# A change to a kernel

A Trainium2 kernel in Tile. Each change is traced through the code before it is run; then its result is given, and at the end why.

## The inputs

From the reference program:

~~~python
D_MODEL = 1024
BATCH = 1
SEQ = 256
DEPTH = 2
GRID_W = 64
CTX_LEN = 256
CHUNK = 128
A_GROUP_DIM = 128
A_GROUPS = D_MODEL // A_GROUP_DIM
D_A = A_GROUPS * A_GROUP_DIM
R_HEADS = 4
R_QK_DIM = D_MODEL // 8
R_V_DIM = D_MODEL // 4
D_RQK = R_HEADS * R_QK_DIM
D_RV = R_HEADS * R_V_DIM
D_IN = 2 * D_A + 2 * D_RQK + 2 * D_RV + 2 * D_MODEL
KV_START = 2 * D_A + D_RQK
KV_END = KV_START + D_RQK + D_RV
ROPE_BASE = 10000.0
MOE_GROUPS = 4
EXPERTS_PER_GROUP = 8
N_EXPERTS = MOE_GROUPS * EXPERTS_PER_GROUP
TOP_K = 2
EXPERT_FF = D_MODEL // 2
MOE_BLOCK = 128
EPS = 1e-6
kernel_name = 'hybrid_sgu_retention_hmoe_dit'
_drawn_inputs = setup_inputs
def setup_inputs(seed: int = 0) -> dict:
    key = jax.random.key(seed)
    ks = jax.random.split(key, 24)
    f32 = jnp.float32
    d = D_MODEL
    def nrm(k, shape, s):
        return jax.random.normal(k, shape, f32) * s
    base_logit = jnp.log(2.0 ** (5.0 + jnp.arange(R_HEADS, dtype=f32)) - 1.0)
    return {
        'x': nrm(ks[0], (BATCH, SEQ, d), 1.0),
        'c': nrm(ks[1], (BATCH, d), 1.0),
        'ctx': nrm(ks[2], (BATCH, CTX_LEN, d), 1.0),
        'c_ctx': nrm(ks[3], (d,), 1.0),
        'w_ada': nrm(ks[4], (DEPTH, d, 6 * d), 0.5 * d ** -0.5),
        'b_ada': nrm(ks[5], (DEPTH, 6 * d), 0.02),
        'g_mix': 1.0 + nrm(ks[6], (DEPTH, d), 0.02),
        'g_ffn': 1.0 + nrm(ks[7], (DEPTH, d), 0.02),
        'w_in': nrm(ks[8], (DEPTH, d, D_IN), d ** -0.5),
        'w_s': nrm(ks[9], (DEPTH, A_GROUPS, CHUNK, CHUNK), CHUNK ** -0.5),
        'b_s': 1.0 + nrm(ks[10], (DEPTH, A_GROUPS, CHUNK), 0.02),
        'g_sgu': 1.0 + nrm(ks[11], (DEPTH, D_A), 0.02),
        'decay_logit': base_logit + nrm(ks[12], (DEPTH, 2, R_HEADS), 0.1),
        'w_pa': nrm(ks[13], (DEPTH, D_A, d), D_A ** -0.5),
        'w_pb': nrm(ks[14], (DEPTH, D_RV, d), D_RV ** -0.5),
        'w_out': nrm(ks[15], (DEPTH, d, d), d ** -0.5),
        'w_group': nrm(ks[16], (DEPTH, d, MOE_GROUPS), d ** -0.5),
        'b_group': nrm(ks[17], (DEPTH, MOE_GROUPS), 0.01),
        'w_erouter': nrm(ks[18], (DEPTH, d, N_EXPERTS), d ** -0.5),
        'b_erouter': nrm(ks[19], (DEPTH, N_EXPERTS), 0.01),
        'w1': nrm(ks[20], (DEPTH, N_EXPERTS, d, EXPERT_FF), d ** -0.5),
        'w3': nrm(ks[21], (DEPTH, N_EXPERTS, d, EXPERT_FF), d ** -0.5),
        'w2': nrm(ks[22], (DEPTH, N_EXPERTS, EXPERT_FF, d), EXPERT_FF ** -0.5),
        'g_final': 1.0 + nrm(ks[23], (d,), 0.02),
    }
def setup_inputs(seed=0):
    import zlib
    import numpy as np
    out = dict(_drawn_inputs(seed))
    spreads = {}
    factors = {'g_mix': 4.774,
     'g_ffn': 3.173,
     'b_s': 5.356,
     'g_sgu': 8.0,
     'b_group': 8.0,
     'b_erouter': 6.847,
     'g_final': 2.905}
    for name, (base, spread) in spreads.items():
        noise = np.random.default_rng([zlib.crc32(name.encode()), seed]).standard_normal(out[name].shape)
        drawn = base * np.exp(spread * noise) if base else spread * noise
        out[name] = jnp.asarray(drawn.astype(out[name].dtype))
    for name, factor in factors.items():
        out[name] = (out[name] * factor).astype(out[name].dtype)
    return out
~~~

## The kernel

This version passes the check below. Parts that the changes do not touch are left out, as marked.

~~~python
import math
from contextlib import ExitStack
import numpy as np
import concourse.bass as bass
import concourse.tile as tile
from concourse import mybir
from concourse.masks import make_identity
from concourse._compat import with_exitstack
F32 = mybir.dt.float32
F32R = mybir.dt.float32r
BF16 = mybir.dt.bfloat16
I32 = mybir.dt.int32
# ... lines 13 to 17 left out
P = 128
D = 1024
KD = D // P
NX = 256
NTOK = 512
# ... lines 23 to 26 left out
EXPERTS = 32
# ... lines 28 to 32 left out
EPS = 1e-6
# ... lines 34 to 49 left out
):
    nc = tc.nc
    depth = w_in.shape[0]
    V, S, G, T = nc.vector, nc.scalar, nc.gpsimd, nc.tensor
    const = ctx.enter_context(tc.tile_pool(name="const", bufs=1))
# ... lines 55 to 59 left out
    ps = ctx.enter_context(tc.tile_pool(name="ps", bufs=8, space=PSUM))
    dr = ctx.enter_context(tc.tile_pool(name="dr", bufs=1, space=DRAM))
    ctx.enter_context(tc.manual_schedule(engines={mybir.EngineType.PE, mybir.EngineType.SP}))
# ... lines 63 to 66 left out
    def bank():
        return ps.tile([P, 512], F32, tag="mm", name=nm("mm"))
    def t2t(shape=(P, 512), dt=F32):
        return t2.tile(list(shape), dt, tag="t2", name=nm("t2"))
    def a4t(shape=(P, D), dt=F32):
        return a4.tile(list(shape), dt, tag="a4", name=nm("a4"))
    def u4t(shape=(P, D), dt=F32):
        return u4.tile(list(shape), dt, tag="u4", name=nm("u4"))
    def small(shape, dt=F32, tag=None, bufs=2):
        return sm.tile(list(shape), dt, tag=tag, name=nm(tag), bufs=bufs)
# ... lines 77 to 80 left out
    crow = t2t((2 * KD, P))
    grow = t2t((4 * KD, P))
    xs = []
    for t in range(4):
        xt = u4t()
        src = x_d[0, t * P:(t + 1) * P] if t < 2 else ctx_d[0, (t - 2) * P:(t - 1) * P]
        nc.sync.dma_start(xt, src)
        xs.append(xt)
        if t == 0:
            nc.sync.dma_start(crow[0:KD], c_d.rearrange("o (k p) -> (o k) p", p=P))
        elif t == 1:
# ... lines 92 to 94 left out
    ident = const.tile([P, P], F32, name="ident")
    make_identity(nc, ident)
    iota = const.tile([P, P], F32, name="iota")
    G.iota(iota, pattern=[[1, P]], base=0, channel_multiplier=0, allow_small_or_imprecise_dtypes=True)
    after_p = t2t((P, P))
    G.iota(after_p, pattern=[[1, P]], base=0, channel_multiplier=-1, allow_small_or_imprecise_dtypes=True)
    upper = const.tile([P, P], BF16, name="upper")
    V.tensor_scalar(out=upper, in0=after_p, scalar1=0.0, scalar2=None, op0=ALU.is_gt)
# ... lines 103 to 109 left out
    ada_d = [dr.tile([2, 6 * D], F32, name=f"ada{l}") for l in range(depth)]
    dec = const.tile([P, 16], F32, name="dec")
    ENG3 = {mybir.EngineType.DVE, mybir.EngineType.Activation, mybir.EngineType.Pool}
    start = ExitStack()
    start.enter_context(tc.manual_schedule(engines=ENG3))
    S.activation(first_silu, mhalf, AF.Silu)
    cst = const.tile([P, KD, 2], F32, name="cst")
    cst32 = u4t((P, KD, 32))
    V.memset(cst32, 0.0)
    gcol = const.tile([P, 4, KD], F32, name="gcol")
    biases = [t2t((P, 256)) for _ in range(2)]
    for b in biases:
        G.memset(b, 0.0)
    def rows_turned():
        S.activation(crow, crow, AF.Silu)
        tp = bank()
        T.transpose(tp[:, 0:2 * KD], crow, ident[0:2 * KD, 0:2 * KD])
        V.tensor_copy(cst32[:, :, 0:2], tp[:, 0:2 * KD].rearrange("p (i k) -> p k i", i=2))
        V.tensor_copy(cst, cst32[:, :, 0:2])
        tp = bank()
        T.transpose(tp[:, 0:4 * KD], grow, ident[0:4 * KD, 0:4 * KD])
# ... lines 131 to 134 left out
    def log_decay():
        lt = t2t((P, 3, 16))
        ax, yy, acc = lt[:, 0], lt[:, 1], lt[:, 2]
        V.tensor_scalar(out=ax, in0=dec, scalar1=-1.0, scalar2=None, op0=ALU.mult)
        V.tensor_tensor(out=ax, in0=ax, in1=dec, op=ALU.min)
        S.activation(yy, ax, AF.Exp)
        V.tensor_scalar(out=ax, in0=yy, scalar1=2.0, scalar2=None, op0=ALU.add)
        V.reciprocal(ax, ax)
        V.tensor_tensor(out=yy, in0=yy, in1=ax, op=ALU.mult)
        V.tensor_tensor(out=ax, in0=yy, in1=yy, op=ALU.mult)
# ... lines 145 to 148 left out
        V.tensor_tensor(out=acc, in0=acc, in1=yy, op=ALU.mult)
        V.tensor_scalar(out=ax, in0=dec, scalar1=0.0, scalar2=None, op0=ALU.min)
        V.scalar_tensor_tensor(out=lgf, in0=acc, scalar=-2.0, in1=ax, op0=ALU.mult, op1=ALU.add)
        V.tensor_scalar(out=lgs[:, 0], in0=lg[:, :, 1], scalar1=-1.0, scalar2=None, op0=ALU.mult)
        V.tensor_scalar(out=lgs[:, 1], in0=lg[:, :, 0], scalar1=float(NX), scalar2=None, op0=ALU.mult)
        V.tensor_scalar(out=lgs[:, 2], in0=lg[:, :, 1], scalar1=float(NX), scalar2=None, op0=ALU.mult)
    def rsqrt(dst, src):
        n = src.shape[-1]
        G.tensor_tensor(out=dst, in0=src, in1=mhalf[:, 0:n], op=ALU.pow)
    def rms_of(ss):
        V.tensor_scalar(out=ss, in0=ss, scalar1=1.0 / D, scalar2=EPS, op0=ALU.mult, op1=ALU.add)
        rs = small([P, 1], tag="rs", bufs=4)
        rsqrt(rs, ss)
        return rs
    def rms_scale(xt):
        junk = t2t((P, D), BF16)
        ss = small([P, 1], tag="ss", bufs=4)
        S.activation(junk, xt, AF.Square, accum_out=ss)
        return rms_of(ss)
    low_by = [V]
    def split_w(raw, shape=(P, 4, 256), view=None):
# ... lines 170 to 172 left out
        S.activation(hi, rv, AF.Copy)
        low_by[0].tensor_tensor(out=lo, in0=rv, in1=hi.bitcast(F32), op=ALU.subtract)
        return hi, lo
    between = ExitStack()
# ... lines 177 to 182 left out
            deferred.pop(0)[1]()
        if background and ticks[0] % (2 if layer[0] else 8):
            background.pop(0)()
    def defer(n, fn):
        deferred.append((ticks[0] + n, fn))
        deferred.sort(key=lambda d: d[0])
# ... lines 189 to 194 stand in the diff
        nc.sync.dma_start(raw, src[kh * 512:(kh + 1) * 512, c0:c0 + 256].rearrange("(k p) n -> p k n", p=P))
        return (lambda: split_w(raw)) if later else split_w(raw)
    def piece_qk(l, h, kh):
        raw = wp.tile([P, 4, 2, P], F32, tag="raw", name=nm("raw"))
        for i, c0 in enumerate((Q0, K0)):
            nc.sync.dma_start(raw[:, :, i], w_in[l, kh * 512:(kh + 1) * 512, c0 + h * DK:c0 + (h + 1) * DK].rearrange("(k p) n -> p k n", p=P))
        hi, lo = split_w(raw, (P, 8, 2, 64), raw.rearrange("p k i (f e) -> p (k i) e f", e=2))
        return (hi.rearrange("p (k i) e f -> p k (i e f)", i=2), lo.rearrange("p (k i) e f -> p k (i e f)", i=2))
    def mm3(out, sh, sl, mh, ml, first, last):
        T.matmul(out, lhsT=sh, rhs=mh, start=first, stop=False)
        T.matmul(out, lhsT=sh, rhs=ml, start=False, stop=False)
        return T.matmul(out, lhsT=sl, rhs=mh, start=False, stop=last)
    coming, ready, taken, layer, units = [], [], [0], [0], []
    def pump(n):
        l = layer[0]
        for _ in range(n):
            j = len(units)
            if j == EXPERTS * 12:
# ... lines 213 to 217 left out
            if 8 <= j < 8 + AHEAD[l] or (tag == "a4" and j < EXPERTS * 12 - 36):
                tl = a4t((P, 2, 512))
            elif tag and tag != "a4" and j < EXPERTS * 12 - 12:
                tl = wp.tile([P, 2, 512], F32, tag=tag, name=nm(tag))
            else:
                tl = u4t((P, 2, 512))
# ... lines 224 to 229 left out
            units.append(tl)
    def fill(n):
        while len(ready) < n and coming:
            ready.append(coming.pop(0)())
    def take():
        fill(3)
        taken[0] += 1
        pump(PRE[layer[0]][0].get(taken[0] - 1, 0))
        return ready.pop(0)
    def feat_major(jobs):
        os_ = [bank() for _ in jobs]
        for kh in range(2):
            wt = take()
            for o, (f, act, t0, t1) in zip(os_, jobs):
                for k in range(4):
                    ah, al = act[kh * 4 + k]
                    i = mm3(o[:, 0:t1 - t0], wt[0][:, k, f * P:(f + 1) * P], wt[1][:, k, f * P:(f + 1) * P],
                            ah[:, t0:t1], al[:, t0:t1], kh == 0 and k == 0, kh == 1 and k == 3)
            tick()
        return os_, i
    def tok_half(jobs, os_, kh, alone=False, between=None):
        wt = take()
        for o, (act, t0) in zip(os_, jobs):
            for k in range(4):
                ah, al = act[kh * 4 + k]
                i = mm3(o, ah[:, t0:t0 + P], al[:, t0:t0 + P], wt[0][:, k], wt[1][:, k], (kh == 0 or alone) and k == 0, (kh == 1 or alone) and k == 3)
            if between:
                between()
        return i
    def tok_major(jobs):
        os_ = [bank()[:, 0:256] for _ in jobs]
# ... lines 261 to 264 left out
    def split_act(dst_hi, dst_lo, src, eng=None):
        S.activation(dst_hi, src, AF.Copy)
        (eng or G).tensor_tensor(out=dst_lo, in0=src, in1=dst_hi.bitcast(F32), op=ALU.subtract)
    def ada_bias(l, v):
        b = t2t((P, 256))
        G.memset(b, 0.0)
        nc.sync.dma_start(b[0:P:32, :], b_ada[l, v * D:(v + 1) * D].rearrange("(j n) -> j n", j=4))
        return b
    raws, nexts = [], []
    def ada_raw(l, v, k, alloc=u4t):
        raw = alloc((P, 4, 256))
        nc.sync.dma_start(raw, w_ada[l, k * P:(k + 1) * P, v * D:(v + 1) * D].rearrange("p (j n) -> p j n", j=4))
        return raw
    HALF = D // 2
    def ada_first_bias(c):
        b = biases[c]
        for i in range(2):
            for v in range(2):
                nc.sync.dma_start(b[64 * v + i:64 * v + 64:32, :],
                                  b_ada[0, v * D + c * HALF:v * D + (c + 1) * HALF].rearrange("(j n) -> j n", j=2))
    def ada_first(c):
        o = bank()
        units_ = []
        def load():
            k = len(units_)
            raw = u4t((P, 2, HALF))
            nc.sync.dma_start(raw, w_ada[0, k * P:(k + 1) * P, 0:2 * D].rearrange("p (v n) -> p v n", v=2)[:, :, c * HALF:(c + 1) * HALF])
            units_.append(raw)
        def step(k):
            for v in range(2):
                for j in range(2):
                    g = 32 * (2 * v + j)
                    T.matmul(o[g:g + 32, 0:256], lhsT=cst32[:, k, :], rhs=units_[k][:, v, j * 256:(j + 1) * 256], start=(k == 0),
                             stop=(k == KD - 1), tile_position=(0, g))
        def finish(b):
            r = t2t((P, 256))
            V.tensor_tensor(out=r, in0=o[:, 0:256], in1=b, op=ALU.add)
            o2 = bank()
            for c_ in range(2):
                T.transpose(o2[:, c_ * P:(c_ + 1) * P], r[:, c_ * P:(c_ + 1) * P], ident)
# ... lines 305 to 391 left out
        for hh in range(2):
# ... lines 393 to 421 left out
    def plan(l):
        va_order = [(pc, kh) for pc in range(4) for kh in range(2)]
        if l == 0:
            va_order.sort(key=lambda a: (a[0] >= HEAD, a[1] if a[0] < HEAD else a[0], a[0] if a[0] < HEAD else a[1]))
        for kh, src, cols in ([(kh, w_in, VA0 + pc * 256) for pc, kh in va_order]
                              + [(kh, w_in, U0 + pc * 256) for pc in range(4) for kh in range(2)]
                              + [(kh, w, c0 + pc * 256) for pc in range(4) for w, c0 in ((w_in, GA0), (w_pa, 0)) for kh in range(2)]):
            coming.append(lambda kh=kh, src=src, cols=cols: piece(src[l], cols, kh))
        for h in range(HEADS):
            coming.extend([lambda kh=kh, h=h: piece_qk(l, h, kh) for kh in range(2)])
            coming.extend([lambda kh=kh, c=c: piece(w_in[l], c, kh) for c in (V0 + h * DV, GR0 + h * DV) for kh in range(2)])
        coming.extend([lambda kh=kh, c=c: piece(w_in[l], GB0 + c * 256, kh) for c in range(4) for kh in range(2)])
        coming.extend([lambda kh=kh, c=c: piece(w_pb[l], c * 256, kh) for c in range(4) for kh in range(2)])
        coming.extend([lambda kh=kh, c=c: out_piece(l, c, kh) for c in range(4) for kh in range(2)])
    plan(0)
    for l in range(depth):
        last = l == depth - 1
        layer[0], taken[0] = l, 0
        units.clear()
        nt = 2 if last else 4
# ... lines 442 to 444 left out
        def normed(ts):
            r = []
            for t in ts:
                rs = rms_scale(xs[t])
                xx = xs[t]
# ... lines 450 to 487 left out
                        (G if w[2] == "G" else V).tensor_tensor(out=lo_, in0=h, in1=hi.bitcast(F32), op=ALU.subtract)
        if not last:
            xx = normed(range(2))
# ... lines 491 to 591 left out
        for pc in range(4):
# ... lines 593 to 599 left out
            else:
                os_, _ = tok_major(tj)
# ... lines 602 to 609 left out
        V.tensor_scalar(out=vr[:, 0:nt], in0=mv[:, 0:nt, 1], scalar1=EPS, scalar2=None, op0=ALU.add)
# ... lines 611 to 623 left out
        for pc in range(4):
            os_, _ = feat_major(fj)
# ... lines 626 to 645 left out
        for pc in range(4):
# ... lines 647 to 650 left out
            os_, _ = feat_major(fj)
# ... lines 652 to 656 left out
            os_, _ = feat_major([(f, yT, 0, nq) for f in range(2)])
# ... lines 658 to 665 left out
        for h in range(HEADS):
# ... lines 667 to 675 left out
            os_, _ = feat_major(qkj)
# ... lines 677 to 709 left out
            def values(scs=scs, yb=yb, vh=vh, vl=vl, gr=gr):
                st = small([P, 4, 6], tag="ost")
                mv = small([P, 4, 2], tag="omv")
                rs = small([P, 4], tag="ors")
# ... lines 714 to 737 left out
            os_, _ = tok_major(kvj)
# ... lines 739 to 741 left out
            os_, _ = tok_major(tj)
# ... lines 743 to 758 left out
        for _ in range(ns):
# ... lines 760 to 762 left out
        routing = ExitStack()
        routing.enter_context(tc.manual_schedule(engines=ENG3))
# ... lines 765 to 775 left out
        res = []
        for t in range(nt):
            if l == 0:
                rt = u4t()
# ... lines 780 to 782 left out
            res.append(rt)
        split = nt == 4
        h2 = [u4t() for _ in range(nt)]
# ... lines 786 to 788 left out
        oh = small([P, 4, 2, EXPERTS], tag="oh", bufs=1)
        ohs = small([P, 4, EXPERTS], BF16, tag="ohs", bufs=1)
# ... lines 791 to 793 left out
        def residual(pc, ts, os_, ms):
            cs = slice(pc * 256, (pc + 1) * 256)
            for t, o in zip(ts, os_):
                V.tensor_tensor(out=o, in0=o, in1=ms[t // 2][:, 0], op=ALU.mult)
            for t, o in zip(ts, os_):
                V.tensor_tensor(out=res[t][:, cs], in0=res[t][:, cs], in1=o, op=ALU.add)
            for t, o in zip(ts, os_):
                (G if pc < 3 else V).tensor_tensor(out=h2[t][:, cs], in0=res[t][:, cs], in1=ms[t // 2][:, 1], op=ALU.mult)
            for t, o in zip(ts, os_):
                S.activation(o, res[t][:, cs], AF.Square, accum_out=ssq[:, t, pc:pc + 1])
        def turned(pc, ts):
            o = bank()
            for j, t in enumerate(ts):
                for f in range(2):
                    T.transpose(o[:, (2 * j + f) * P:(2 * j + f + 1) * P], h2[t][:, pc * 256 + f * P:pc * 256 + (f + 1) * P], ident)
            r = t2t()
            n = 2 * len(ts) * P
            S.activation(r[:, 0:n], o[:, 0:n], AF.Copy)
            return r
        def logits(pc, ts, r, o):
            for j, t in enumerate(ts):
                for f in range(2):
                    T.matmul(o[:, t * 36:(t + 1) * 36], lhsT=r[:, (2 * j + f) * P:(2 * j + f + 1) * P], rhs=wr[:, 2 * pc + f],
                             start=(f == 0), stop=(f == 1))
        def route_piece(pc):
            rs_ = [turned(pc, (2 * i, 2 * i + 1)) for i in range(ns)]
            def rest():
                o = bank()
# ... lines 822 to 829 left out
        for pc in range(3):
            os_, _ = tok_major([(mT[t // 2], t % 2 * P) for t in range(nt)])
# ... lines 832 to 834 left out
        wts = [take() for _ in range(2)]
        sh2 = []
        for i in range(ns):
            tl = u4t()
            nc.sync.dma_start(tl, ada_d[l][i, 3 * D:4 * D].partition_broadcast(P))
            sh2.append(tl)
        pump(PRE[l][1])
        def out_tile(t, amid=None):
            o = bank()
# ... lines 844 to 851 left out
        def final(t):
            V.tensor_reduce(out=rs4[:, t:t + 1], in_=ssq[:, t], axis=X, op=ALU.add)
            V.tensor_scalar(out=rs4[:, t:t + 1], in0=rs4[:, t:t + 1], scalar1=1.0 / D, scalar2=EPS, op0=ALU.mult, op1=ALU.add)
            rsqrt(rs4[:, t:t + 1], rs4[:, t:t + 1])
        def scaled(t):
            S.activation(h2[t], h2[t], AF.Copy, scale=rs4[:, t:t + 1])
            G.tensor_tensor(out=h2[t], in0=h2[t], in1=sh2[t // 2], op=ALU.add)
        def first_part(t):
            h2h[t] = u4t((P, D), F32R)
            S.activation(h2h[t], h2[t], AF.Copy)
        def second_part(t, eng):
            h2l[t] = u4t((P, D), F32R)
            eng.tensor_tensor(out=h2l[t], in0=h2[t], in1=h2h[t].bitcast(F32), op=ALU.subtract)
# ... lines 865 to 867 left out
        lob = bank()
# ... lines 869 to 875 left out
        for op in ("o0 r o1 R t0 o2 l0 t1 s0 O3 l2 t3 s1 l3" if nt == 4 else "o0 r t0 o1 R l0 t1 l1").split():
# ... lines 877 to 879 left out
            elif op == "R":
                rest()
            elif op[0] == "o":
                gate_c = out_tile(t)
            elif op[0] == "O":
                gate_c = out_tile(t, {2: lambda: last_logits(1), 5: lambda: last_turned(2)})
            elif op[0] == "t":
                last_turned(t)
            elif op[0] == "s":
# ... lines 889 to 894 stand in the diff
        if split:
            for t in range(nt):
                first_part(t)
            second_part(0, G)
        lrv, lobv = lr[:, 0:nt], lob[:, 0:nt * 36].rearrange("p (t e) -> p t e", e=36)
        V.tensor_tensor(out=lobv, in0=lobv, in1=lrv, op=ALU.add)
        V.tensor_tensor(out=lobv, in0=lobv, in1=rs4[:, 0:nt, None].to_broadcast([P, nt, 36]), op=ALU.mult)
        V.tensor_tensor(out=lo[:, 0:nt, 0:36].rearrange("p (s t) e -> p s t e", t=2), in0=lobv.rearrange("p (s t) e -> p s t e", t=2),
                        in1=rc[:, 0:ns, None, :].to_broadcast([P, ns, 2, 36]), op=ALU.add)
# ... lines 904 to 914 left out
        V.tensor_tensor(out=goh, in0=iota[:, None, 0:GROUPS].to_broadcast([P, nt, GROUPS]),
                        in1=gf.to_broadcast([P, nt, GROUPS]), op=ALU.is_equal)
        V.tensor_scalar(out=goh, in0=goh, scalar1=-LOW, scalar2=LOW, op0=ALU.mult, op1=ALU.add)
        ein = lr[:, :, 0:EXPERTS]
        V.tensor_tensor(out=ein[:, 0:nt].rearrange("p t (g e) -> p t g e", g=GROUPS),
                        in0=lo[:, 0:nt, 0:32].rearrange("p t (g e) -> p t g e", g=GROUPS),
                        in1=goh[:, :, :, None].to_broadcast([P, nt, GROUPS, PER_GROUP]), op=ALU.add)
# ... lines 922 to 928 left out
        ohp = lob[:, 320:320 + nt * EXPERTS].rearrange("p (t e) -> p t e", e=EXPERTS)
        for j, dst in ((1, ohp), (0, oh[:, 0:nt, 0])):
            V.tensor_tensor(out=dst, in0=iota[:, None, 0:EXPERTS].to_broadcast([P, nt, EXPERTS]),
                            in1=efp[:, :, j:j + 1].to_broadcast([P, nt, EXPERTS]), op=ALU.is_equal)
        V.tensor_tensor(out=ohs[:, 0:nt], in0=ohp, in1=oh[:, 0:nt, 0], op=ALU.add)
        pp = bank()
        for t in range(nt):
            for s in range(t + 1):
                T.matmul(pp[:, t * EXPERTS:(t + 1) * EXPERTS], lhsT=ones_bf if s < t else upper, rhs=ohs[:, s],
                         start=(s == 0), stop=(s == t))
# ... lines 939 to 944 stand in the diff
        where = lr[:, :, 0:EXPERTS]
        def slots(e0, n, pm, src, ts):
            V.tensor_tensor(out=pm[:, ts, 0:n * CAP].rearrange("p t (e s) -> p t e s", e=n),
                            in0=iota[:, None, None, 1:CAP + 1].to_broadcast([P, ts.stop - ts.start, n, CAP]),
                            in1=src[:, ts, e0:e0 + n, None].to_broadcast([P, ts.stop - ts.start, n, CAP]), op=ALU.is_equal)
        if split:
            pm = a4t((P, 4, 256), F32R)
            slots(0, 4, pm, far, slice(0, 2))
            slots(0, 4, pm, far, slice(2, 4))
            for t in range(1, nt):
                second_part(t, V)
        else:
            pm = t2t((P, 4, P), F32R)
            slots(0, 2, pm, far, slice(0, nt))
        V.tensor_copy(where[:, 0:nt], far)
        negm = small([P, 4, 1], tag="negm", bufs=1)
        V.tensor_scalar(out=negm[:, 0:nt], in0=gm[:, 0:nt, 0:1], scalar1=-1.0, scalar2=None, op0=ALU.mult)
# ... lines 962 to 964 left out
        V.tensor_tensor(out=dex[:, 0:nt], in0=em[:, 0:nt, 1:2], in1=em[:, 0:nt, 0:1], op=ALU.subtract)
        for t in range(nt):
            S.activation(ge, lo[:, t, 32:32 + GROUPS], AF.Exp, bias=negm[:, t], accum_out=gs[:, t])
# ... lines 968 to 972 left out
        def place(base, n, dst):
            for t in range(nt):
                V.tensor_scalar(out=dst[:, t, 0:n], in0=iota[:, 0:n], scalar1=base[:, 2 * t:2 * t + 1], scalar2=None, op0=ALU.is_equal)
                V.scalar_tensor_tensor(out=dst[:, t, 0:n], in0=iota[:, 0:n], scalar=base[:, 2 * t + 1:2 * t + 2], in1=dst[:, t, 0:n].bitcast(F32),
                                       op0=ALU.is_equal, op1=ALU.add)
        def dispatch_some(pm, n, xg, hh, o=None, ks=range(4)):
            o = o or bank()
            for k in ks:
                for t in range(nt):
                    T.matmul(o[:, k * n:(k + 1) * n], lhsT=h2[t].rearrange("t (a p j) -> t a j p", p=P, j=2)[:, hh * 2 + k // 2, k % 2], rhs=pm[:, t, 0:n].bitcast(F32),
                             start=(t == 0), stop=(t == nt - 1))
            if ks[-1] == 3:
                S.activation(xg[:, hh * 4:hh * 4 + 4, 0:n], o[:, 0:4 * n].rearrange("p (k n) -> p k n", k=4), AF.Copy)
            return o
        def gather(pm, n, hh, o=None, ts=range(nt)):
            o = o or bank()
            for t in ts:
                for part in range(2):
                    T.matmul(o[0:n, :], lhsT=pm[:, t, 0:n], rhs=(h2l if part else h2h)[t][:, hh * 512:(hh + 1) * 512],
                             start=(t == 0 and part == 0), stop=(t == nt - 1 and part == 1))
            return o
        def gathered(o, n):
            y = t2t()
            V.tensor_copy(y[0:n], o[0:n])
            return y
        def spread(y, n, xg, hh):
            o = bank()
            for k in range(4):
                T.transpose(o[:, k * n:(k + 1) * n], y[0:n].rearrange("n (a p j) -> n a j p", p=P, j=2)[:, k // 2, k % 2], ident[0:n, 0:n])
            S.activation(xg[:, hh * 4:hh * 4 + 4, 0:n], o[:, 0:4 * n].rearrange("p (k n) -> p k n", k=4), AF.Copy)
        def dispatch(pm, n, xg, hh):
            if split:
# ... lines 1005 to 1007 left out
        def places(base, n):
            pm = t2t((P, 4, P), F32R)
            place(base, n, pm)
            return pm
        def quad_places(q):
            pm = a4t((P, 4, 256), F32R)
            slots(4 * q, 4, pm, where, slice(0, nt))
            return pm
        def quad_tiles():
            return [a4t((P, 4, 256)) for _ in range(2)]
        def quad_block(pm, xq, k, held):
            if k % 2 == 0:
                held.append(bank())
            o = held[-1]
            for t in range(nt):
                for part in range(2):
                    T.matmul(o[:, k % 2 * 256:(k % 2 + 1) * 256],
                             lhsT=(h2l if part else h2h)[t].rearrange("t (a p j) -> t a j p", p=P, j=2)[:, k // 2, k % 2], rhs=pm[:, t],
                             start=(t == 0 and part == 0), stop=(t == nt - 1 and part == 1))
            if k % 2:
                S.activation(xq[k // 4][:, k % 4 - 1:k % 4 + 1], o.rearrange("p (k n) -> p k n", k=2), AF.Copy)
        def pair_places(pr):
            pm = t2t((P, 4, P), F32R)
            slots(2 * pr, 2, pm, where, slice(0, nt))
            return pm
        def combine_parts(pm, n, w, pt=None):
            o = bank()
            for t in range(nt):
                T.transpose(o[0:n, t * P:(t + 1) * P], pm[:, t, 0:n].bitcast(F32), ident)
            pt = t2t((P, NTOK), F32R) if pt is None else pt
            S.activation(pt[0:n, 0:nq], o[0:n, 0:nq], AF.Copy)
            m = n // CAP
            o = bank()
            for t in range(nt):
                T.matmul(o[0:n, 0:2 * m], lhsT=pm[:, t, 0:n], rhs=w(t), start=(t == 0), stop=(t == nt - 1))
            sw = small([P, 2], tag="sw", bufs=3)
            for e2 in range(m):
                for n2 in range(2):
                    V.tensor_reduce(out=sw[n2 * 64:(n2 + 1) * 64, e2:e2 + 1], in_=o[e2 * 64:(e2 + 1) * 64, 2 * e2:2 * e2 + 2], axis=X, op=ALU.add)
            return pt, sw
        def expert(xg, s0, wa, wb, wc, mid=None, after_in=None, after_turn=None, banks=1):
            o = bank()
            for k in range(KD):
# ... lines 1051 to 1053 left out
                for h, w in ((0, wb), (1, wa)):
                    T.matmul(o[h * 64:(h + 1) * 64, :], lhsT=x[:, s0:s0 + 64], rhs=w(k), start=(k == 0), stop=(k == KD - 1),
                             tile_position=(0, 64 * h))
            hh = t2t()
# ... lines 1058 to 1061 left out
            o = bank()
            for s in range(4):
                T.transpose(o[:, s * 64:(s + 1) * 64], hh[0:64, s * P:(s + 1) * P], ident[0:64, 0:64])
            hTt = t2t((P, 4, 64))
            S.activation(hTt, o[:, 0:256].rearrange("p (s n) -> p s n", s=4), AF.Copy)
            if after_turn:
                after_turn()
            o = [bank() for _ in range(banks)]
            for s in range(4):
                for n in range(2):
                    T.matmul(o[n % banks][n * 64:(n + 1) * 64, :], lhsT=hTt[:, s], rhs=wc(s)[:, n * 512:(n + 1) * 512],
                             start=(s == 0), stop=(s == 3), tile_position=(0, 64 * n))
            return [o[n % banks][n * 64:(n + 1) * 64, :] for n in range(2)]
        def weighted(o, e2, sw, ys):
            for n in range(2):
                src, w = o[n], sw[n * 64:(n + 1) * 64, e2:e2 + 1]
                dh, dl = (ys[n][e2 * 64:(e2 + 1) * 64, part] for part in range(2))
                S.activation(dh, src, AF.Copy, scale=w)
                V.scalar_tensor_tensor(out=dl, in0=src, scalar=w, in1=dh.bitcast(F32), op0=ALU.mult, op1=ALU.subtract)
        g2 = []
        def collected(pt, ys, n, t, hh):
            o = bank()
            for part in range(2):
                T.matmul(o, lhsT=pt[0:n, t * P:(t + 1) * P], rhs=ys[hh][0:n, part], start=(part == 0), stop=(part == 1))
            return o
        def gated(o, t, hh, eng):
            hs = slice(hh * 512, (hh + 1) * 512)
# ... lines 1089 to 1098 stand in the diff
            for part in range(2):
                for k in range(4):
                    for t in range(nt):
                        T.matmul(held0[k // 2][:, k % 2 * 256:(k % 2 + 1) * 256],
                                 lhsT=(h2l if part else h2h)[t].rearrange("t (a p j) -> t a j p", p=P, j=2)[:, k // 2, k % 2], rhs=pm[:, t],
                                 start=(k % 2 == 0 and t == 0 and part == 0), stop=(k % 2 == 1 and t == nt - 1 and part == 1))
            for k in range(0, 4, 2):
                S.activation(xg[0][0][:, k:k + 2], held0[k // 2].rearrange("p (k n) -> p k n", k=2), AF.Copy)
# ... lines 1107 to 1109 left out
        wm = lo[:, :, 0:EXPERTS]
        wml = small([P, 4, EXPERTS, 2], F32R, tag="wml", bufs=1)
# ... lines 1112 to 1114 left out
        def weights():
# ... lines 1116 to 1121 left out
            wt_ = t2t((P, 4, EXPERTS))
            for j in range(2):
                V.tensor_tensor(out=(wt_ if j else wm)[:, 0:nt], in0=oh[:, 0:nt, j],
                                in1=wgt[:, 0:nt, j:j + 1].to_broadcast([P, nt, EXPERTS]), op=ALU.mult)
            V.tensor_tensor(out=wm[:, 0:nt], in0=wm[:, 0:nt], in1=wt_[:, 0:nt], op=ALU.add)
            S.activation(wml[:, 0:nt, :, 0], wm[:, 0:nt], AF.Copy)
            V.tensor_tensor(out=wml[:, 0:nt, :, 1], in0=wm[:, 0:nt], in1=wml[:, 0:nt, :, 0].bitcast(F32), op=ALU.subtract)
            V.tensor_copy(cn, pc_[:, 0:EXPERTS])
        cn = small([P, EXPERTS], tag="cn", bufs=1)
        def blocks():
            ov, oe, zero, os2 = (a for a in [t2t((P, 4, EXPERTS))] for a in (a[:, 0], a[:, 1], a[:, 2], a[:, 3]))
# ... lines 1133 to 1139 left out
            sel = t2t((P, 4, 2, EXPERTS))
# ... lines 1141 to 1148 left out
            V.tensor_tensor(out=selv, in0=ohv, in1=os2[:, None, :].to_broadcast([P, W, EXPERTS]), op=ALU.mult)
# ... lines 1150 to 1157 left out
            V.scalar_tensor_tensor(out=blk[:, 0:W], in0=ost[:, 0:W], scalar=float(EXPERTS - 1), in1=mq[:, 0:W], op0=ALU.add, op1=ALU.add)
# ... lines 1159 to 1162 left out
            le = t2t((P, 16, EXPERTS))
            V.tensor_tensor(out=le, in0=iota[:, 0:16, None].to_broadcast([P, 16, EXPERTS]), in1=oe[:, None, :].to_broadcast([P, 16, EXPERTS]), op=ALU.is_ge)
            V.tensor_reduce(out=bend, in_=le, axis=X, op=ALU.add)
            V.tensor_copy(novi, oe[:, EXPERTS - 1:EXPERTS])
        def weights_of(pr):
            return lambda t: wml[:, t, 2 * pr:2 * pr + 2].rearrange("p e s -> p (e s)")
        todo, parts, pms = None, [None] * 17, [pm] + [None] * 16
        def slots_of(pr):
            return pms[pr // 2][:, :, pr % 2 * P:(pr % 2 + 1) * P] if split else pms[pr]
        def parts_of(pr):
            parts[pr] = combine_parts(slots_of(pr), P, weights_of(pr), a4t((P, NTOK), F32R) if pr == EXPERTS // 2 - 1 else None)
        held = []
# ... lines 1175 to 1177 left out
        for e in range(EXPERTS):
            pr, e2 = divmod(e, 2)
            q, e4 = divmod(e, 4)
            more = pr + 1 < EXPERTS // 2
            more4 = split and q + 1 < EXPERTS // 4
            half = []
            def rest_of_pair():
                dispatch(pms[0], P, xg[0], 1)
                weights()
            def rest_of_quad():
                for k in (6, 7):
                    quad_block(pms[0], xg[0], k, held0)
# ... lines 1190 to 1197 stand in the diff
                    if more4 and e4 == 1:
                        blocks_of(q + 1, (0, 1))
                    elif more4 and e4 == 3:
                        parts_of(pr + 1)
                        blocks_of(q + 1, (4,))
                elif more:
                    if xg[1] is None:
                        xg[1] = a4t((P, KD, P))
# ... lines 1206 to 1212 stand in the diff
                        row_everywhere(g2[0])
                if split:
                    if e4 == 0:
# ... lines 1216 to 1230 stand in the diff
                    if last:
                        nc.sync.dma_start(tl[0:1], ada_d[l][i:i + 1, 5 * D:6 * D])
                    else:
                        nc.sync.dma_start(tl, ada_d[l][i, 5 * D:6 * D].partition_broadcast(P))
                    g2.append(tl)
            pump(12 * (e + 3) - len(units))
            fs = expert_weights(e)
            units[12 * e:12 * e + 12] = [None] * 12
            if e2 == 0 and more and not split:
                pms[pr + 1] = pair_places(pr + 1)
# ... lines 1241 to 1246 stand in the diff
                ys = [a4t((P, 2, 512), F32R) for _ in range(2)]
            weighted(o, e2, parts[pr][1], ys)
# ... lines 1249 to 1257 stand in the diff
        with tc.If(nov > 0):
            with tc.For_i(0, nov, 1):
                oneh = small([P, 16], tag="oneh", bufs=1)
                V.tensor_scalar(out=oneh, in0=iota[:, 0:16], scalar1=cntr, scalar2=None, op0=ALU.is_equal)
                pick = small([P, 16], tag="pick", bufs=1)
                cur = small([P, 2], tag="cur", bufs=1)
# ... lines 1264 to 1268 left out
                V.tensor_scalar(out=sb, in0=cntr, scalar1=float(CAP), scalar2=float(EXPERTS * CAP), op0=ALU.mult, op1=ALU.add)
# ... lines 1270 to 1275 left out
                wo = t2t((P, 5, EXPERTS))
                we = wo[:, 4:5]
                V.tensor_scalar(out=we[:, 0], in0=iota[:, 0:EXPERTS], scalar1=cur[:, 0:1], scalar2=None, op0=ALU.is_equal)
                V.tensor_tensor(out=wo[:, 0:nt], in0=wm[:, 0:nt], in1=we.to_broadcast([P, nt, EXPERTS]), op=ALU.mult)
# ... lines 1280 to 1282 left out
                S.activation(wcl[:, 0:nt, 0], wc_[:, 0:nt], AF.Copy)
                V.tensor_tensor(out=wcl[:, 0:nt, 1], in0=wc_[:, 0:nt], in1=wcl[:, 0:nt, 0].bitcast(F32), op=ALU.subtract)
                po, so = combine_parts(pm, CAP, lambda t: wcl[:, t])
                ev = nc.values_load(cure[0:1, 0:1], engines=(mybir.EngineType.SP,), min_val=0, max_val=EXPERTS - 1)
                fs = []
                for wd, m in ((w1, KD), (w3, KD), (w2, 4)):
# ... lines 1289 to 1292 left out
                    for i in range(4):
                        tl = u4t((P, q, 1024 // q))
                        nc.sync.dma_start(tl, src[:, i])
                        tls.append(tl)
                    fs.append(lambda k, tls=tls, q=q: tls[k // q][:, k % q])
                o = expert(xo, 0, fs[0], fs[1], fs[2])
                yo = [u4t((P, 2, 512), F32R) for _ in range(2)]
# ... lines 1300 to 1315 stand in the diff
                ss = small([P, 1], tag="ss", bufs=4)
                V.tensor_scalar(out=ss, in0=sq[:, t, 0:1], scalar1=sq[:, t, 1:2], scalar2=EPS, op0=ALU.add, op1=ALU.add)
# ... lines 1318 to 1330 stand in the diff
            for t in range(2):
                if t:
                    scales[1] = scale_of(1)
                if not last:
                    V.tensor_scalar(out=xx[t], in0=res[t], scalar1=scales[t], scalar2=None, op0=ALU.mult)
                else:
                    for hh in range(2):
# ... lines 1338 to 1347 stand in the diff
        'w_pa', 'w_pb', 'w_out', 'w_group', 'b_group', 'w_erouter', 'b_erouter', 'w1', 'w3', 'w2', 'g_final']
def _rotary_table():
    n_freq = DK // 4
    inv = (np.float32(10000.0) ** (-np.arange(n_freq, dtype=np.float32) / np.float32(n_freq))).astype(np.float32)
    rows = NX // GRID_W
    row = np.repeat(np.arange(rows, dtype=np.float32), GRID_W)
    col = np.tile(np.arange(GRID_W, dtype=np.float32), rows)
    ang = np.concatenate([row[:, None] * inv, col[:, None] * inv], axis=-1).T
    co, si = np.cos(ang), np.sin(ang)
    return np.stack([np.concatenate([co, co]), np.concatenate([si, -si])], axis=1).astype(np.float32)
def kernel(**inputs):
# ... lines 1359 to 1362 left out
    for name in _INS + ['rotary']:
        a = _rotary_table() if name == 'rotary' else np.ascontiguousarray(inputs[name])
        arrays[f"in_{name}_dram"] = a
        args.append(nc.dram_tensor(f"in_{name}_dram", a.shape, mybir.dt.from_np(a.dtype), kind="ExternalInput").ap())
    args.append(nc.dram_tensor("out_0_dram", (1, NX, D), F32, kind="ExternalOutput").ap())
# ... lines 1368 to 1371 left out
~~~

## The check

Each version is built for the chip and then run in the instruction-level simulator with its race detector on. The run must end, and the outputs must be finite and agree with the reference within bounds. A version can fail by a data race, a semaphore race, a deadlock, NaN or inf, wrong values, a read of memory that it has not written, or a refusal by the build. The simulator fills memory that was never written with NaN and refuses most reads of bytes that still belong to an earlier tile. Tile gives a tile its slot at its first write; tiles of one tag take their slots in the order in which the code first writes them, while other ready work may be reordered; a deadlock over slots is found when the kernel is built.

## Change 1, to the kernel above

~~~diff
--- before.py
+++ after.py
@@ -189,6 +189,10 @@
     def flush():
         while deferred:
             deferred.pop(0)[1]()
+    def keep_busy(n):
+        o = bank()
+        for _ in range(n):
+            T.matmul(o[:, 0:P], lhsT=ident, rhs=iota, start=True, stop=True)
     later = []
     def piece(src, c0, kh):
         raw = wp.tile([P, 4, 256], F32, tag="raw", name=nm("raw"))
@@ -889,6 +893,8 @@
                 scaled_at_once(t)
             else:
                 last_logits(t)
+        if last:
+            keep_busy(15)
         for t in range(nt - 2, nt):
             scaled(t)
         pump(PRE[l][2])
@@ -939,6 +945,8 @@
         pc_ = bank()
         for t in range(nt):
             T.matmul(pc_[:, 0:EXPERTS], lhsT=ones_bf, rhs=ohs[:, t], start=(t == 0), stop=(t == nt - 1))
+        if last:
+            keep_busy(3)
         far = lob[:, 0:nt * EXPERTS].rearrange("p (t e) -> p t e", e=EXPERTS)
         V.scalar_tensor_tensor(out=far, in0=pp[:, 0:nt * EXPERTS].rearrange("p (t e) -> p t e", e=EXPERTS), scalar=1.0, in1=ohs[:, 0:nt],
                                op0=ALU.add, op1=ALU.mult)
@@ -1089,10 +1097,9 @@
             y = t2t()
             V.tensor_tensor(out=y, in0=o, in1=g2[t // 2][:, hs], op=ALU.mult)
             eng.tensor_tensor(out=res[t][:, hs], in0=res[t][:, hs], in1=y, op=ALU.add)
-        def collect(pt, ys, n, eng):
-            for t in range(nt):
-                for hh in range(2):
-                    gated(collected(pt, ys, n, t, hh), t, hh, eng)
+        def collect(pt, ys, n, eng, which=slice(None)):
+            for t, hh in [(t, hh) for t in range(nt) for hh in range(2)][which]:
+                gated(collected(pt, ys, n, t, hh), t, hh, eng)
         if split:
             xg = [quad_tiles(), None]
             held0 = [bank() for _ in range(2)]
@@ -1190,8 +1197,12 @@
                 weights()
             mids = {2: lambda: [quad_block(pms[0], xg[0], k, held0) for k in (4, 5)], 3: rest_of_quad} if split else {4: rest_of_pair}
             def after_in(e=e, pr=pr, e2=e2, q=q, e4=e4, half=half, todo=todo, more=more, more4=more4):
-                if e2 == 0 and todo:
+                if split and q == EXPERTS // 4 - 1:
+                    collect(*todo, P, G, (slice(0, 3), slice(3, 6), slice(0, 3), slice(4, 7))[e4])
+                elif e2 == 0 and todo:
                     collect(*todo, P, G)
+                if last and e == EXPERTS - 1:
+                    keep_busy(5)
                 if e == 0:
                     parts_of(0)
                 if split:
@@ -1206,7 +1217,7 @@
                     if e2:
                         parts_of(pr + 1)
                     half.append(dispatch_some(pms[pr + 1], P, xg[(pr + 1) % 2], e2, None, range(2)))
-            def after_turn(e=e, pr=pr, e2=e2, q=q, e4=e4, half=half, more=more, more4=more4):
+            def after_turn(e=e, pr=pr, e2=e2, q=q, e4=e4, half=half, todo=todo, more=more, more4=more4):
                 if e == 1:
                     blocks()
                     if last:
@@ -1216,15 +1227,12 @@
                         parts_of(pr + 1)
                     elif more4:
                         blocks_of(q + 1, ((2,), (3,), (5, 6, 7))[e4 - 1])
+                    else:
+                        collect(*todo, P, G, (slice(6, 8), slice(3, 4), slice(7, 8))[e4 - 1])
                 elif more:
                     dispatch_some(pms[pr + 1], P, xg[(pr + 1) % 2], e2, half[0], range(2, 4))
-                if not last and e == EXPERTS - 1:
-                    routing.close()
-                    between.enter_context(tc.manual_schedule(engines=ENG3))
-                    plan(l + 1)
-                    later.append(1)
-                    fill(3)
-                    later.clear()
+                if last and e == EXPERTS - 1:
+                    keep_busy(2)
             if e == 1:
                 for i in range(ns):
                     tl = u4t()
@@ -1241,6 +1249,15 @@
             if e4 == 1 and more4:
                 pms[q + 1] = quad_places(q + 1)
                 xg[(q + 1) % 2] = quad_tiles()
+            if not last and e == EXPERTS - 1:
+                routing.close()
+                between.enter_context(tc.manual_schedule(engines=ENG3))
+                plan(l + 1)
+                later.append(1)
+                fill(3)
+                later.clear()
+                for i in range(3):
+                    ready[i] = ready[i]()
             o = expert(xg[(q if split else pr) % 2], (e4 if split else e2) * 64, *fs, mids if e == 0 else None, after_in, after_turn,
                        2 if e == EXPERTS - 1 else 1)
             if e2 == 0:
@@ -1249,9 +1266,16 @@
             if e2:
                 todo = (parts[pr][0], ys)
         if last:
-            routing.close()
             gfin = u4t()
             nc.sync.dma_start(gfin, g_final.partition_broadcast(P))
+        keep_busy(6)
+        os_ = {(t, hh): collected(*todo, P, t, hh) for t0 in range(0, nt, 2) for hh in range(2) for t in (t0, t0 + 1)}
+        y10 = t2t()
+        S.activation(y10, os_[1, 0], AF.Copy)
+        G.tensor_tensor(out=y10, in0=y10, in1=g2[0][:, 0:512], op=ALU.mult)
+        G.tensor_tensor(out=res[1][:, 0:512], in0=res[1][:, 0:512], in1=y10, op=ALU.add)
+        for t, hh in ((0, 0), (0, 1), (1, 1)):
+            gated(os_[t, hh], t, hh, V)
         nov = nc.values_load(novi[0:1, 0:1], min_val=0, max_val=16)
         cntr = small([P, 1], tag="cntr", bufs=1)
         V.memset(cntr, 0.0)
@@ -1300,16 +1324,11 @@
                 weighted(o, 0, so, yo)
                 collect(po, yo, CAP, V)
                 V.tensor_scalar(out=cntr, in0=cntr, scalar1=1.0, scalar2=None, op0=ALU.add)
-        with tc.manual_schedule(engines=ENG3) if last else ExitStack():
+        if True:
+            if not last:
+                keep_busy(9)
             sq = small([P, 2, 2], tag="sq", bufs=1)
             junk = t2t((P, 512), BF16)
-            if not last:
-                ready[0] = ready[0]()
-                low_by[0] = G
-                ready[1] = ready[1]()
-                low_by[0] = V
-            os_ = {(t, hh): collected(*todo, P, t, hh) for t0 in range(0, nt, 2) for hh in range(2) for t in (t0, t0 + 1)}
-            y10 = t2t()
             def square(t, hh):
                 S.activation(junk, res[t][:, hh * 512:(hh + 1) * 512], AF.Square, scale=D ** -0.5, accum_out=sq[:, t, hh:hh + 1])
             def scale_of(t):
@@ -1318,13 +1337,9 @@
                 rs = small([P, 1], tag="rs", bufs=4)
                 rsqrt(rs, ss)
                 return rs
-            S.activation(y10, os_[1, 0], AF.Copy)
-            G.tensor_tensor(out=y10, in0=y10, in1=g2[0][:, 0:512], op=ALU.mult)
-            G.tensor_tensor(out=res[1][:, 0:512], in0=res[1][:, 0:512], in1=y10, op=ALU.add)
-            for t, hh in ((0, 0), (0, 1), (1, 1)):
-                gated(os_[t, hh], t, hh, V)
-                square(t, hh)
-            square(1, 0)
+            for t in range(2):
+                for hh in range(2):
+                    square(t, hh)
             scales = [scale_of(0), None]
             if not last:
                 xx = [u4t() for _ in range(2)]
@@ -1338,10 +1353,8 @@
                         hs = slice(hh * 512, (hh + 1) * 512)
                         V.scalar_tensor_tensor(out=res[t][:, hs], in0=res[t][:, hs], scalar=scales[t], in1=gfin[:, hs], op0=ALU.mult, op1=ALU.mult)
                         nc.sync.dma_start(out_d[0, t * P:(t + 1) * P, hs], res[t][:, hs])
-            if not last:
-                low_by[0] = G
-                ready[2] = ready[2]()
-                low_by[0] = V
+            if last:
+                routing.close()
         rest_of = [] if last else [lambda t=t, hh=hh, o=os_[t, hh], f=gated: f(o, t, hh, G) for t in (2, 3) for hh in range(2)]
         xs = res
 _INS = ['x', 'c', 'ctx', 'c_ctx', 'w_ada', 'b_ada', 'g_mix', 'g_ffn', 'w_in', 'w_s', 'b_s', 'g_sgu', 'decay_logit',
~~~

### Trace

1. Hunks in order.
- a. New `keep_busy(n)`: one "mm" bank, n fp32 matmuls of `ident` by `iota` into `o[:, 0:P]`, never read.
- b, c. `keep_busy(15)` and `keep_busy(3)` in the last layer's routing.
- d. `collect` gains `which`, a slice of the (t, hh) list.
- e, f. In layer 0 (`split`), experts 28 to 31 spread the collects over `after_in` and `after_turn`. `keep_busy(5)` and `keep_busy(2)` run at the last expert of the last layer.
- g. `routing.close()`, `plan`, `fill(3)` move in front of `expert` for e=31. All three `split_w` calls now run there (wp tags).
- h. `keep_busy(6)`, the `os_` banks (8 in layer 0, 4 in layer 1), `y10` and the three `gated` move in front of `tc.If`.
- i. `keep_busy(9)` follows the If when not last. The squares run after the If. `routing.close()` for the last layer moves to the end.

2. Legality of `keep_busy`. Both operands are fp32 SBUF tiles of [128, 128], written at the start by `make_identity(nc, ident)` and `G.iota(iota, ...)`. The output is 128 fp32 columns, inside one bank. Each matmul has `start=True`, which clears bits only in its own bank, and two live tiles never share a bank. The values 0 to 127 are finite.

3. Coverage of the sliced collects, nt=4, list of 8 entries. `todo` is set under `if e2:` after each odd expert and bound as a default argument at the start of the next trip.
- e=28 (e4=0): todo is pair 13, and `after_in` takes 0:3. `after_turn` takes the `if e4 == 0: parts_of` branch.
- e=29 (e4=1): todo is still pair 13. `after_in` takes 3:6 and `after_turn` takes index 0, 6:8. Pair 13 is complete.
- e=30 (e4=2): todo is pair 14. `after_in` takes 0:3 and `after_turn` takes 3:4.
- e=31 (e4=3): `after_in` takes 4:7 and `after_turn` takes 7:8. Pair 14 is complete.

Each entry appears once. Pair 15 goes through `os_`. For q<7 the `elif e2 == 0 and todo` path is the old one. The arithmetic is unchanged apart from addition order.

4. Longer life of `pt` and `ys`. Pair 13's `ys` (two a4 tiles) now live until e=29, while pair 14's `ys` are first written by `weighted` at the end of e=28. That makes four `ys` tiles live at once. In q=7 `more4` is false, so no `quad_places` or next `quad_tiles` take a4 slots, which frees about three. `pt` of pair 13 holds a t2 slot one expert longer. The pool depths are in left-out lines, so no shortage can be shown.

5. Moving pair 15's collection before the If. Overflow blocks add into `res` through `collect(po, yo, CAP, V)`. Addition commutes, and `square(t, hh)` now stands after the If, reading all four halves of `res[0]` and `res[1]`. `sq[:, t, 0:1]` and `sq[:, t, 1:2]` are both written before `scale_of`. `g2` is loaded at e=1, before its reads. This closes.

6. PSUM count at the If, layer 0. The pool is `tc.tile_pool(name="ps", bufs=8, space=PSUM)` with the single tag "mm". `os_` takes banks in this order: (0,0), (1,0), (0,1), (1,1), (2,0), (3,0), (2,1), (3,1). The first four are read before the If by `S.activation(y10, os_[1, 0], ...)` and the three `gated`. The last four are read only by `rest_of = ... f(o, t, hh, G) for t in (2, 3)`, which runs in the next layer. So four banks stay held across the If and the loop. Before the If, the `keep_busy(6)` bank has no reader and frees after its last matmul. The expert-31 banks free after `weighted`. Eight `os_` banks fit once those are released, and their readers do not wait on later PE work. `pp` and `pc_` were last read in `far` and `weights()`, and `lob` before `weights()`.

7. Does the loop body fit into the four free banks? Its printed allocations are: two banks in `combine_parts`, the dispatch banks, three in `expert` with `banks=1`, and eight sequential ones in `collect`. Each is written by PE and drained by ACT or DVE before a later bank depends on it:
- The transpose bank drains by `S.activation(pt...)`.
- The `sw` bank drains by the `tensor_reduce` calls.
- The output bank drains by `weighted`.
- Each collected bank drains by `gated`.

No printed line needs more than two or three at once. With allocation from a free pool, four suffice. Tiles already cross the If in other tags (`res` and `g2` in u4, which the body also allocates), but the Trainium skill does not say how slots divide around a conditional block, so this stays open as a possible slot deadlock. After the If, `keep_busy(9)` takes a fifth bank, within 8.

8. SBUF across the If. Before the change `pt` and `ys` of pair 15 crossed the If. Now all `collected` matmuls precede it, so those free earlier. `y10` is finished before the If. Newly crossing are the three `hi`/`lo` pairs from `split_w`, where the raws crossed before.

9. Does the earlier `split_w` wait on a slot held by expert weights? `pump` places units in wp tags only under `j < EXPERTS * 12 - 12`, that is j<372, experts up to 30. Expert 31's units come from `u4t`. At the new position, expert 30's matmuls are already issued in code, so the wp slots free without ACT or DVE work that follows the splits in the `between` manual order. Expert 30's `weighted` precedes them as well. `fill(3)` with `later` set stores three lambdas, and `ready[i]()` turns each into (hi, lo). The removed calls after the If are therefore all replaced. `low_by[0]` stays V, which is legal for an SBUF subtract. The tags and depth for `hi` and `lo` are in left-out lines. `take` already keeps three pieces ready through `fill(3)`.

10. Schedules. In the last layer `routing` now stays open over the If and closes at `if last: routing.close()`, exactly once. In layer 0 `between` was already open over the If. Code order is a valid dataflow order in both, since every read follows its write in the text.

11. Last layer PSUM. `keep_busy(15)` runs beside `lob`. `keep_busy(3)` runs beside `lob`, `pp` and `pc_`, giving four banks. At e=31 each busy bank stands beside one expert bank, and the output then takes two (`banks=2`). All four `os_` banks are drained before the If. Nothing exceeds 8.

12. Weighing. No certain fault appears in the printed lines. The slices cover every entry once, and the squares follow the overflow adds. The riskiest new access is the deferred read of `os_[2..3, hh]`, four banks held over the If and loop. It is closed by `bufs=8` and the body's short bank lifetimes. A slot deadlock in ps, t2 or a4 remains possible, followed by a build refusal. The forecast is a pass.

Verdict before the run: it passes the check (chance of passing: 62 in 100).

### Result

The version deadlocked.

~~~text
DeadlockException: Deadlock detected!
Tile mm_1793_9251 (needed by I-9216, BassTileConditionalBlock from kernel.py::1282) is waiting for a slot of tag 'mm' of pool 'ps' (bufs=8); only 4 of that tag's slots are held (by mm_1776_9175, mm_1777_9178, mm_1778_9181, mm_1779_9184), but this control-flow block can't start until as many are free as its body uses.
If the tiles on a line above must be live at the same time, raise bufs= for their tag or give some of them another tag.
  line 1381, in kernel: with tile.TileContext(nc) as tc:
~~~

## Trying a fix

The message says that the block at I-9216, the conditional block, cannot start because `mm_1776_9175`, `mm_1777_9178`, `mm_1778_9181` and `mm_1779_9184` hold four of the 8 "mm" slots. They match the last four of layer 0's eight `os_` banks, t=2 and t=3. The change moved `os_` before `tc.If`, but `rest_of` reads these four only in the next layer. Short lifetimes inside the body do not help: its whole need must be free at entry, and four are too few. `pt` and `ys` of pair 15 can cross instead, as they did before the change, and `parts_of` gives this `pt` tag "a4". So only t=0 and t=1, drained before the If, stay there. The other four collects go behind it. In the last layer nothing is left over, since nt is 2.

~~~diff
--- before.py
+++ after.py
@@ -1270,5 +1270,5 @@
             nc.sync.dma_start(gfin, g_final.partition_broadcast(P))
         keep_busy(6)
-        os_ = {(t, hh): collected(*todo, P, t, hh) for t0 in range(0, nt, 2) for hh in range(2) for t in (t0, t0 + 1)}
+        os_ = {(t, hh): collected(*todo, P, t, hh) for hh in range(2) for t in range(2)}
         y10 = t2t()
         S.activation(y10, os_[1, 0], AF.Copy)
@@ -1328,4 +1328,5 @@
             if not last:
                 keep_busy(9)
+                os_.update({(t, hh): collected(*todo, P, t, hh) for hh in range(2) for t in (2, 3)})
             sq = small([P, 2, 2], tag="sq", bufs=1)
             junk = t2t((P, 512), BF16)
~~~

No printed "mm" tile now crosses the If: `gated` and `y10` drain the first four banks, and the `keep_busy(6)` bank has no reader. Behind it, four `os_` banks and one busy bank make five of 8. Pair 15's `pt` and two `ys` hold three a4 slots across the block, as in the passing version. The split weights also cross it in left-out tags; a shortage there, or a fault hidden so far, is the remaining risk. A pass is likely. Chance of passing: 85 in 100.

The patched version passed the check.

The pass confirms that the four banks for t = 2, 3 blocked the entry, and that `pt` and `ys` of pair 15 can cross the block; the patched version was not run on a chip. The patch cures the fault for the check. It gives up the early collection for t = 2, 3. Draining these four through `gated` before `tc.If` would also free the banks, but give up the deferral in `rest_of`.

## Why change 1 failed

The deciding rule comes from the message alone: the block can't start "until as many are free as its body uses". The message does not say how that need is counted. The body prints at least 13 `bank()` tiles with `nt` = 4: 2 in `combine_parts`, 3 in `expert` and 8 in `collect`. The need is not that count: the patched version builds with 8 slots, so it is at most 8, and by the message it is more than the four that were free. Before the change the same `os_` was filled after the block, so none of its banks was held at the entry.

On a chip. The build stops while the instructions are being ordered, so no program exists and nothing reaches a chip.

The trace in hindsight. Step 6 counted correctly that four banks stay held over the If and the loop. Its clause "their readers do not wait on later PE work" is false for those four: `rest_of` runs after the block, and the block's body holds PE work.

Step 7 went wrong with "With allocation from a free pool, four suffice." It assumed, unchecked, that a block can start with fewer free banks than its body uses, because the body returns them one after another. Tile schedules an If body as one unit. The diff showed that `os_` had earlier been filled after the block.

Step 7 left the point open, yet step 12 declared it "closed by `bufs=8` and the body's short bank lifetimes", which is false and turned the forecast to a pass.

The possible t2 or a4 shortage of steps 4 and 12 did not occur: the patched version keeps the sliced collects. The slice counts of step 3 hold.

To carry over. When a change moves tile allocations ahead of a `tc.If` block, list the tiles of each tag that are written before the block and still used in it or after it, and compare the slots left with what the body needs of that tag. A short lifetime inside the body does not show that the block can start.
